# A change to a kernel

A Trainium2 kernel in Tile for eight cores. Each change is traced through the code before it is run; then its result is given, and at the end why.

## The inputs

From the reference program:

~~~python
D_MODEL = 2048
BATCH = 1
SEQ = 256
DEPTH = 1
CHUNK = 64
HEAD_DIM = 64
SWA_HEADS = (D_MODEL // 2) // HEAD_DIM
SWA_KV_HEADS = 2
SWA_GROUP = SWA_HEADS // SWA_KV_HEADS
WINDOW = 128
WINDOW_CHUNKS = WINDOW // CHUNK
BAND = WINDOW_CHUNKS * CHUNK
SB_HEADS = (D_MODEL // 2) // HEAD_DIM
SB_BLOCK = 128
NUM_BUCKETS = 32
MAX_DISTANCE = 128
W_QA = SWA_HEADS * HEAD_DIM
W_KVA = SWA_KV_HEADS * HEAD_DIM
W_SB = SB_HEADS * HEAD_DIM
MIX_WIDTH = W_QA + W_SB
IN_WIDTH = W_QA + 2 * W_KVA + 3 * W_SB
SPLITS = (W_QA, W_QA + W_KVA, W_QA + 2 * W_KVA, W_QA + 2 * W_KVA + W_SB, W_QA + 2 * W_KVA + 2 * W_SB)
D_FF = -(-8 * D_MODEL // (3 * 256)) * 256
N_MOD = 6
EPS = 1e-6
kernel_name = "hybrid_swa_sink_stickbreak_adaln_block"
_drawn_inputs = setup_float32
def setup_float32(seed: int = 0) -> dict:
    key = jax.random.key(0)
    ks = jax.random.split(key, 20)
    f32 = jnp.float32
    nrm = lambda k, shape, s: jax.random.normal(k, shape, f32) * s
    return {
        "x": nrm(ks[0], (BATCH, SEQ, D_MODEL), 1.0),
        "c": nrm(ks[1], (BATCH, D_MODEL), 1.0),
        "w_ada": nrm(ks[2], (DEPTH, D_MODEL, N_MOD * D_MODEL), 0.5 * D_MODEL ** -0.5),
        "b_ada": nrm(ks[3], (DEPTH, N_MOD * D_MODEL), 0.01),
        "g_mix": 1.0 + nrm(ks[4], (DEPTH, D_MODEL), 0.02),
        "w_in": nrm(ks[5], (DEPTH, D_MODEL, IN_WIDTH), D_MODEL ** -0.5),
        "b_in": nrm(ks[6], (DEPTH, IN_WIDTH), 0.02),
        "rel_bias": nrm(ks[7], (NUM_BUCKETS, SWA_HEADS), 0.5),
        "sinks": nrm(ks[8], (DEPTH, SWA_HEADS), 1.0),
        "g_out_a": 1.0 + nrm(ks[9], (DEPTH, W_QA), 0.02),
        "g_out_b": 1.0 + nrm(ks[10], (DEPTH, W_SB), 0.02),
        "w_o": nrm(ks[11], (DEPTH, MIX_WIDTH, D_MODEL), MIX_WIDTH ** -0.5),
        "b_o": nrm(ks[12], (DEPTH, D_MODEL), 0.02),
        "g_ffn": 1.0 + nrm(ks[13], (DEPTH, D_MODEL), 0.02),
        "w_gate": nrm(ks[14], (DEPTH, D_MODEL, D_FF), D_MODEL ** -0.5),
        "w_up": nrm(ks[15], (DEPTH, D_MODEL, D_FF), D_MODEL ** -0.5),
        "w_down": nrm(ks[16], (DEPTH, D_FF, D_MODEL), D_FF ** -0.5),
        "g_final": 1.0 + nrm(ks[17], (D_MODEL,), 0.02),
    }
def setup_float32(seed=0):
    import zlib
    import numpy as np
    out = dict(_drawn_inputs(seed))
    spreads = {}
    factors = {'b_ada': 3.798,
     'g_mix': 8.0,
     'b_in': 3.714,
     'sinks': 8.0,
     'g_out_a': 8.0,
     'g_out_b': 8.0,
     'b_o': 8.0,
     'g_ffn': 8.0,
     'g_final': 2.838}
    for name, (base, spread) in spreads.items():
        noise = np.random.default_rng([zlib.crc32(name.encode()), seed]).standard_normal(out[name].shape)
        drawn = base * np.exp(spread * noise) if base else spread * noise
        out[name] = __import__('jax').numpy.asarray(drawn.astype(out[name].dtype))
    for name, factor in factors.items():
        out[name] = (out[name] * factor).astype(out[name].dtype)
    return out
def setup_inputs():
    return {k: jnp.asarray(v).astype(jnp.bfloat16) for k, v in setup_float32(0).items()}
~~~

## The kernel

This version passes the check below.

~~~python
import math
import numpy as np
import ml_dtypes
import concourse.bass as bass
from concourse import mybir
BF = mybir.dt.bfloat16
F32 = mybir.dt.float32
F16 = mybir.dt.float16
AF = mybir.ActivationFunctionType
OP = mybir.AluOpType
AX = mybir.AxisListType
ALL = ("core_a", "core_b", "hbm")
EPS = 1e-6
def input_shard_spec():
    return {
        "x": (None, None, ALL),
        "g_mix": (None, ALL),
        "w_in": (None, ALL, None),
        "rel_bias": (None, ALL),
        "sinks": (None, ALL),
        "g_out_a": (None, ALL),
        "g_out_b": (None, ALL),
        "w_o": (None, None, ALL),
        "b_o": (None, ALL),
        "g_ffn": (None, ALL),
        "w_gate": (None, None, ALL),
        "w_up": (None, None, ALL),
        "w_down": (None, ALL, None),
        "g_final": (ALL,),
    }
def t5_bucket(rel):
    n = np.abs(rel)
    nf = np.maximum(n, 1).astype(np.float32)
    scale = np.float32(math.log(128 / 8))
    large = 8 + (np.log(nf / np.float32(8)) / scale * np.float32(8)).astype(np.int32)
    large = np.minimum(large, 15)
    return (rel > 0).astype(np.int32) * 16 + np.where(n < 8, n, large)
def build_consts():
    p = np.arange(128)
    c = {}
    c["ident"] = np.eye(128)
    c["flip"] = np.eye(128)[::-1]
    c["negtri"] = -(p[:, None] > p[None, :]).astype(np.float32)
    z = np.zeros((128, 136))
    z[p, 7 + (p % 16) * 8] = 1
    c["zsel"] = z
    c["ma"] = (p[:, None] // 8 == p[None, :] // 8).astype(np.float32)
    rel = np.arange(320) - 191
    er = np.zeros((32, 320))
    bucket = t5_bucket(rel)
    ok = (rel >= -127) & (rel <= 127)
    er[bucket[ok], np.arange(320)[ok]] = 1
    off, cols = {}, 0
    for k, v in c.items():
        off[k] = (cols, v.shape[1])
        cols += v.shape[1]
    return np.concatenate([c[k] for k in c], axis=1).astype(ml_dtypes.bfloat16), off, er.astype(ml_dtypes.bfloat16)
def kernel(tc, ins, outs):
    nc = tc.nc
    G = [list(range(8))]
    cnp, coff, enp = build_consts()
    cdram = nc.inline_tensor(cnp, name="consts")
    edram = nc.inline_tensor(enp, name="buckets")
    ET = mybir.EngineType
    from contextlib import ExitStack
    with ExitStack() as es:
        es.enter_context(tc.manual_schedule())
        sb = es.enter_context(tc.sbuf_pool(name="sb", bufs=1))
        pp = es.enter_context(tc.psum_pool(name="pp", bufs=8))
        dr = es.enter_context(tc.tile_pool(name="dr", bufs=1, space=bass.MemoryType.DRAM))
        sb4 = es.enter_context(tc.sbuf_pool(name="sb4", bufs=5))
        sbs = es.enter_context(tc.sbuf_pool(name="sbs", bufs=3))
        def T(shape, dt, name):
            return sb.tile(shape, dt, name=name)
        def TB(shape, dt, name):
            return sb4.tile(shape, dt, name=name, tag="big")
        def TS(shape, dt, name, tag):
            return sbs.tile(shape, dt, name=name, tag=tag)
        def bank(dt=F32):
            n = 512 if dt == F32 else 1024
            return pp.tile([128, n], dt, name="ps", tag="ps")
        def mm(out, lhsT, rhs, start, stop):
            nc.tensor.matmul(out, lhsT, rhs, start=start, stop=stop, skip_group_check=True)
        cst = T([128, cnp.shape[1]], BF, "cst")
        def C(name, lo=0, hi=None):
            o, n = coff[name]
            return cst[:, o + lo:o + (n if hi is None else hi)]
        ident = C("ident")
        warm = T([128, 512], BF, "warm")
        onesb = warm[:, 0:128]
        er = T([32, 320], BF, "er")
        x_own = T([128, 2, 256], BF, "x_own")
        ccol = T([128, 16], BF, "ccol")
        ada1 = [TB([128, 4, 2, 256], BF, f"ada1{q}") for q in range(4)]
        sbw = es.enter_context(tc.sbuf_pool(name="sbw", bufs=1))
        w_in = sbw.tile([128, 2, 4352], BF, name="w_in", tag="wA")
        ada2 = sbw.tile([128, 16, 3, 256], BF, name="ada2", tag="wbig")
        adag = T([128, 16, 256], BF, "adag")
        w_o = T([128, 16, 256], BF, "w_o")
        rows1 = T([14, 128], BF, "rows1")
        rows2 = T([9, 128], BF, "rows2")
        vrow = T([1, 192], BF, "vrow")
        relb = T([32, 2], BF, "relb")
        sink = T([128, 2], BF, "sink")
        st1_r = T([128, 8, 2], F32, "st1_r")
        rkv = T([128, 8, 256], F16, "rkv")
        rqa = T([128, 8, 256], F16, "rqa")
        rqs = T([128, 8, 256], F16, "rqs")
        rks = T([128, 8, 256], F16, "rks")
        rvs = T([128, 8, 256], F16, "rvs")
        og = [T([128, 8, 260], BF, f"og{t}") for t in range(2)]
        yg = [T([128, 8, 260], BF, f"yg{t}") for t in range(2)]
        x1r = [T([128, 256], BF, f"x1r{t}") for t in range(2)]
        gr = T([128, 256], BF, "gr")
        gt2a = T([128, 8, 256], BF, "gt2a")
        rD = [r[:].bitcast(BF).rearrange("p r f -> p (r f)") for r in (rks, rvs)]
        fin = [rqa[:].bitcast(BF), rqs[:].bitcast(BF)]
        recvs = [r[:] for r in (st1_r, rkv, rqa, rqs, rks, rvs, *og, *yg, *x1r, gr, gt2a)]
        NR = len(recvs)
        cc = es.enter_context(tc.collective(replica_groups=G, shared_outs=recvs, sems=NR + 12))
        sem_iter = iter(cc.sems)
        def bcast(dst, src, **kw):
            sem = next(sem_iter)
            inc = cc.remote_dma_broadcast_einops(dst, src, remote_sem=sem, **kw)
            cc.wait_inc(sem, inc, acquire=[dst])
        def gather(dst, src):
            bcast(dst, src, repeat="R p f -> S p R f")
        def gather_bits(dst, src):
            sem = next(sem_iter)
            I32 = mybir.dt.int32
            inc = cc.remote_dma_broadcast_einops(dst.bitcast(I32), src.bitcast(I32), remote_sem=sem, repeat="R p f -> S p R f")
            cc.wait_inc(sem, inc, acquire=[dst])
        def a2a_tok(dst, src, pat):
            bcast(dst, src, rearrange=pat, sizes={"S": 8})
        winv = ins["w_in"][0].rearrange("(b p) c -> p b c", p=128)
        nc.sync.dma_start(out=w_in[:, 0, 1280:2304], in_=winv[:, 0, 1280:2304])
        spid = nc.sync.partition_id()
        gpid = nc.gpsimd.partition_id()
        nc.scalar.dma_start(out=x_own[:], in_=ins["x"][0].rearrange("(t p) d -> p t d", p=128))
        nc.scalar.dma_start(out=ccol[:], in_=ins["c"][0].rearrange("(p k) -> p k", p=128))
        nc.scalar.dma_start(out=relb[:], in_=ins["rel_bias"][:, :])
        nc.scalar.dma_start(out=er[:], in_=edram[:, :])
        nc.scalar.dma_start(out=cst[:], in_=cdram[:, :])
        nc.scalar.preload_act_table_set("natural_log_exp_and_others")
        nc.vector.memset(warm[:], 1.0)
        wps = bank()
        def warm_up(n):
            for i in range(n):
                mm(wps[:], warm[:, 0:128], warm[:], True, True)
        warm_up(8)
        qaZ = T([128, 2, 256], F16, "qaZ")
        qsZ = T([128, 2, 256], F16, "qsZ")
        nc.vector.memset(qaZ[:], 0.0)
        nc.vector.memset(qsZ[:], 0.0)
        pn = T([128, 2, 2, 256], F16, "pn")
        nc.vector.memset(pn[:, 1, :, 0:64], 0.0)
        onesf = T([128, 128], F32, "onesf")
        nc.vector.memset(onesf[:], 1.0)
        nhalf = T([128, 2], F32, "nhalf")
        nc.vector.memset(nhalf[:], -0.5)
        epsc = T([128, 1], F32, "epsc")
        nc.vector.memset(epsc[:], EPS)
        st1 = T([128, 2], F32, "st1")
        for t in range(2):
            junk = TS([128, 256], F32, f"junkx{t}", "junk")
            nc.vector.scalar_tensor_tensor(out=junk[:], in0=x_own[:, t, :], scalar=1.0, in1=x_own[:, t, :], op0=OP.mult, op1=OP.mult, accum_out=st1[:, t:t + 1])
        cact = T([128, 16], F16, "cact")
        ce = T([128, 16], F32, "ce")
        nc.scalar.activation(out=ce[:], in_=ccol[:], func=AF.Exp, scale=-1.0)
        nc.vector.tensor_scalar(ce[:], ce[:], 1.0, None, OP.add)
        nc.vector.reciprocal(out=ce[:], in_=ce[:])
        nc.vector.tensor_tensor(out=cact[:], in0=ce[:], in1=ccol[:], op=OP.mult)
        cactf = T([128, 16], F32, "cactf")
        nc.vector.tensor_tensor(out=cactf[:], in0=ce[:], in1=ccol[:], op=OP.mult)
        ones16 = T([128, 128], F16, "ones16")
        nc.vector.memset(ones16[:], 1.0)
        hist = []
        depth = [4]
        SYNC = mybir.DependencyInfo(mybir.DependencyClass.Sync, mybir.DependencyReason.DATA)
        def ld(out, in_):
            i = nc.sync.dma_start(out=out, in_=in_)
            if len(hist) >= depth[0]:
                tc.add_manual_dep(i.ins, hist[-depth[0]].ins.name, SYNC, reason="prefetch depth")
            hist.append(i)
        adav = ins["w_ada"][0].rearrange("(p k) (j c) -> p k j c", p=128, j=6)
        for q in range(4):
            for j in range(2):
                ld(ada1[q][:, :, j, :], adav[:, 4 * q:4 * q + 4, j, bass.ds(spid * 256, 256)])
        trow = T([1, 320, 2], BF, "trow")
        for h in range(2):
            ps = bank()
            mm(ps[0:1, 0:320], relb[:, h:h + 1], er[:], True, True)
            nc.vector.tensor_copy(out=trow[:, :, h], in_=ps[0:1, 0:320])
        warm_up(3)
        skew = dr.tile([640], BF, name="skew")
        nc.sync.dma_start(out=skew[:].rearrange("(p f) -> p f", p=1), in_=trow[:].rearrange("p u h -> p (u h)"))
        for lo, hi in ((1280, 2304), (2304, 3328), (1024, 1280), (0, 1024), (3328, 4352)):
            if hi - lo > 256:
                for b in range(2):
                    if lo != 1280 or b:
                        ld(w_in[:, b, lo:hi], winv[:, b, lo:hi])
            else:
                ld(w_in[:, :, lo:hi], winv[:, :, lo:hi])
                bsk = T([128, 192, 2], BF, "bsk")
                nc.sync.dma_start(out=bsk[:].rearrange("p k h -> p (k h)"), in_=bass.AP(skew[:].tensor, skew[:].offset, [[2, 128], [1, 384]]))
        def ld_ada2(j):
            for q in range(4):
                ld(ada2[:, 4 * q:4 * q + 4, j, :], adav[:, 4 * q:4 * q + 4, 2 + j, bass.ds(spid * 256, 256)])
        def r2(ap):
            return ap.rearrange("o (b p) -> (o b) p", p=128)
        gq = nc.gpsimd
        badv = ins["b_ada"][0].rearrange("(j c) -> j c", j=6)
        gq.dma_start(out=rows1[0:2, :], in_=r2(ins["g_mix"][:, :]))
        for b in range(2):
            gq.dma_start(out=rows1[2 + 6 * b:8 + 6 * b, :], in_=badv[:, bass.ds(gpid * 256 + 128 * b, 128)])
        gather(st1_r[:], st1[:])
        kv = gpid // 4
        bq = ins["b_in"][0]
        b3 = bq[1280:4352].rearrange("(j c) -> j c", j=3)
        gq.dma_start(out=rows2[0:3, :], in_=b3[:, bass.ds(gpid * 128, 128)])
        gq.dma_start(out=rows2[3:4, :], in_=ins["b_in"][:, bass.ds(gpid * 128, 128)])
        gq.dma_start(out=rows2[4:5, 0:64], in_=ins["b_in"][:, bass.ds(kv * 64 + 1024, 64)])
        gq.dma_start(out=rows2[4:5, 64:128], in_=ins["b_in"][:, bass.ds(kv * 64 + 1024, 64)])
        gq.dma_start(out=vrow[:, 0:64], in_=ins["b_in"][:, bass.ds(kv * 64 + 1152, 64)])
        gq.dma_start(out=vrow[:, 64:192], in_=ins["b_in"][:, bass.ds(gpid * 128 + 3328, 128)])
        gq.dma_start(out=rows2[5:6, :], in_=ins["g_out_a"][:, :])
        gq.dma_start(out=rows2[6:7, :], in_=ins["g_out_b"][:, :])
        gq.dma_start(out=rows2[7:9, :], in_=r2(ins["g_ffn"][:, :]))
        gq.dma_start(out=sink[:], in_=ins["sinks"][:, :].to_broadcast([128, 2]))
        bo_row = T([1, 256], BF, "bo_row")
        gq.dma_start(out=bo_row[:], in_=ins["b_o"][:, :])
        gsend = T([128, 256], BF, "gsend")
        gt2 = T([128, 256], BF, "gt2")
        grow = T([1, 256], BF, "grow")
        gq.dma_start(out=grow[:], in_=ins["b_ada"][:, bass.ds(gpid * 256 + 5 * 2048, 256)])
        def late_small():
            gq.dma_start(out=gsend[:], in_=ins["g_final"][:].unsqueeze(0).to_broadcast([128, 256]))
        def cast(src, dt, name):
            t = T([128, 128], dt, name)
            nc.vector.tensor_copy(out=t[:], in_=src)
            return t
        ident16 = cast(ident, F16, "ident16")
        negtri16 = cast(C("negtri"), F16, "negtri16")
        negones16 = T([128, 128], F16, "negones16")
        nc.vector.memset(negones16[:], -1.0)
        mneg = T([128, 128], BF, "mneg")
        nc.vector.tensor_tensor(out=mneg[:], in0=C("negtri"), in1=ident, op=OP.subtract)
        nc.vector.tensor_scalar(mneg[:], mneg[:], 30000.0, None, OP.mult)
        selk = T([128, 2, 64], F16, "selk")
        nc.vector.tensor_copy(out=selk[:], in_=C("ident", 0, 64).unsqueeze(1).to_broadcast([128, 2, 64]))
        identf = cast(ident, F32, "identf")
        maf = cast(C("ma"), F32, "maf")
        def rstd_of(ssq, n, name, w):
            ms = T([128, w], F32, name + "_ms")
            r = T([128, w], F32, name + "_r")
            nc.vector.tensor_scalar(ms[:], ssq, 1.0 / n, EPS, OP.mult, OP.add)
            nc.gpsimd.tensor_tensor(out=r[:], in0=ms[:], in1=nhalf[:, 0:w], op=OP.pow)
            return r
        def rstd_act(ssq, n, name, w):
            r = T([128, w], F32, name + "_r")
            nc.scalar.activation(out=r[:], in_=ssq, func=AF.Ln, scale=1.0 / n, bias=epsc[:, 0:1])
            nc.scalar.activation(out=r[:], in_=r[:], func=AF.Exp, scale=-0.5)
            return r
        def bcast_cols(r, name):
            d = TS([128, 2, 128], BF, name + "_d", "junk")
            nc.vector.tensor_scalar(d[:, 0, :], identf[:], r[:, 0:1], None, OP.mult)
            nc.vector.scalar_tensor_tensor(out=d[:, 1, :], in0=identf[:], scalar=r[:, 0:1], in1=d[:, 0, :], op0=OP.mult, op1=OP.subtract)
            ps = bank()
            for i in range(2):
                mm(ps[:, 0:128], onesb, d[:, i, :], i == 0, i == 1)
            o = T([128, 128], F32, name + "_b")
            nc.scalar.copy(out=o[:], in_=ps[:, 0:128])
            return o
        ssx = T([128, 2], F32, "ssx")
        nc.vector.tensor_reduce(out=ssx[:], in_=st1_r[:].rearrange("p r s -> p s r"), axis=AX.X, op=OP.add)
        rx = rstd_act(ssx[:], 2048, "rx", 2)
        xn = T([128, 2, 256], F16, "xn")
        for t in range(2):
            nc.vector.tensor_scalar(xn[:, t, :], x_own[:, t, :], rx[:, t:t + 1], None, OP.mult)
        mp1 = bank()
        def mod1(q, j):
            for b in range(2):
                for k in range(4 * q, 4 * q + 4):
                    mm(mp1[:, 2 * j + b:2 * j + b + 1], ada1[q][:, k - 4 * q, j, 128 * b:128 * b + 128], cact[:, k:k + 1], q == 0 and j == 0 and b == 0 and k == 0, k == 15)
        for q in range(2):
            for j in range(2):
                mod1(q, j)
                warm_up(1)
        xnp = bank(F16)
        for t in range(2):
            for b in range(2):
                nc.tensor.transpose(xnp[:, b * 256 + t * 128:b * 256 + t * 128 + 128], xn[:, t, b * 128:b * 128 + 128], ident16[:])
        c1p = bank(BF)
        nc.tensor.transpose(c1p[:, 0:14], rows1[:], ident[0:14, 0:14])
        cv1 = T([128, 14], F32, "cv1")
        nc.vector.tensor_copy(out=cv1[:], in_=c1p[:, 0:14])
        for q in range(2, 4):
            for j in range(2):
                mod1(q, j)
                warm_up(1 if q + j < 4 else 4)
        sh1 = T([128, 2], F32, "sh1")
        A1 = T([128, 2], F32, "A1")
        bad = cv1[:, 2:14].rearrange("p (b j) -> p j b", j=6)
        nc.vector.tensor_tensor(out=sh1[:], in0=mp1[:, 0:2], in1=bad[:, 0, :], op=OP.add)
        nc.vector.tensor_tensor(out=A1[:], in0=mp1[:, 2:4], in1=bad[:, 1, :], op=OP.add)
        nc.vector.scalar_tensor_tensor(out=A1[:], in0=A1[:], scalar=1.0, in1=cv1[:, 0:2], op0=OP.add, op1=OP.mult)
        hT = T([128, 2, 256], F16, "hT")
        for b in range(2):
            nc.vector.tensor_scalar(hT[:, b, :], xnp[:, b * 256:b * 256 + 256], A1[:, b:b + 1], sh1[:, b:b + 1], OP.mult, OP.add)
        bm = T([128, 2, 192], BF, "bm")
        for h in range(2):
            nc.gpsimd.tensor_copy(out=bm[:, h, :], in_=bsk[:, :, h])
        nc.gpsimd.memset(bm[0:64, :, 0:64], -1e30)
        nc.gpsimd.memset(bm[64:128, :, 128:192], -1e30)
        ev = [0]
        def evac(out, in_):
            ev[0] += 1
            if ev[0] % 2 == 1:
                return nc.vector.tensor_copy(out=out, in_=in_)
            return nc.scalar.copy(out=out, in_=in_)
        PROJ = {"qa": 0, "qs": 1280, "ks": 2304, "vs": 3328}
        PDST = {"qa": rqa, "qs": rqs, "ks": rks, "vs": rvs}
        stile = {}
        def proj(nm, parts=range(4)):
            base = PROJ[nm]
            if nm not in stile:
                stile[nm] = TB([128, 8, 256], F16, "s" + nm)
            s = stile[nm]
            for i in parts:
                ps = bank()
                for u in range(2):
                    for b in range(2):
                        c0 = base + 128 * (2 * i + u)
                        mm(ps[:, 256 * u:256 * u + 256], w_in[:, b, c0:c0 + 128], hT[:, b, :], u == 0 and b == 0, b == 1)
                last = evac(s[:, 2 * i:2 * i + 2, :].rearrange("p s f -> p (s f)"), ps[:])
            if i == 3:
                bcast(PDST[nm][:], s[:], rearrange="R p S f -> S p R f")
            return last
        proj("qs")
        proj("ks", (0, 1))
        wkv = T([128, 2, 2, 128], BF, "wkv")
        for j in range(2):
            nc.vector.tensor_copy(out=wkv[:, :, :, 64 * j:64 * j + 64], in_=w_in[:, :, 1024 + 128 * j:1152 + 128 * j].rearrange("p b (h c) -> p b h c", h=2))
        proj("ks", (2, 3))
        skv = TB([128, 8, 256], F16, "skv")
        kvs = T([128, 2, 256], F16, "kvs")
        ps = bank()
        for h in range(2):
            for b in range(2):
                mm(ps[:, 256 * h:256 * h + 256], wkv[:, b, h, :], hT[:, b, :], h == 0 and b == 0, b == 1)
        evac(kvs[:, 0, :], ps[:, 0:256])
        evac(kvs[:, 1, :], ps[:, 256:512])
        for h in range(2):
            nc.vector.tensor_copy(out=skv[:, 4 * h:4 * h + 4, :], in_=kvs[:, h, :].unsqueeze(1).to_broadcast([128, 4, 256]))
        bcast(rkv[:], skv[:], rearrange="R p S f -> S p R f")
        proj("qa")
        gate_ins = proj("vs")
        c2p = bank(BF)
        nc.tensor.transpose(c2p[:, 0:9], rows2[:], ident[0:9, 0:9])
        cv2 = T([128, 9], F32, "cv2")
        nc.vector.tensor_copy(out=cv2[:], in_=c2p[:, 0:9])
        q8 = T([128, 2], F32, "q8")
        for i in range(2):
            nc.vector.tensor_scalar(q8[:, i:i + 1], cv2[:, 3 * i:3 * i + 1], 0.125, None, OP.mult)
        def mod_mm(src, ps=None, ks=range(16)):
            first = ps is None
            if first:
                ps = bank()
            for b in range(2):
                for k in ks:
                    mm(ps[:, b:b + 1], src[:, k, 128 * b:128 * b + 128], cact[:, k:k + 1], first and b == 0 and k == 0, k == 15)
            return ps
        def mod_add(ps, j, name):
            o = T([128, 2], F32, name)
            nc.vector.tensor_tensor(out=o[:], in0=ps[:, 0:2], in1=bad[:, j, :], op=OP.add)
            return o
        def mod_col(src, j, name):
            return mod_add(mod_mm(src), j, name)
        def mod_rows(src, j, name, out, acc=None):
            ps = mod_mm(src, acc)
            yield
            col = mod_add(ps, j, name + "_c")
            d = TS([128, 2, 128], out.dtype, name + "_d", "junk")
            for b in range(2):
                nc.gpsimd.tensor_scalar(d[:, b, :], ident, col[:, b:b + 1], None, OP.mult)
            yield
            ps = bank()
            mm(ps[:, 0:256], onesb, d[:].rearrange("p w f -> p (w f)"), True, True)
            nc.scalar.copy(out=out, in_=ps[:, 0:256])
            yield
        def psum_sum(lhsT, r, ps):
            for R in range(8):
                mm(ps[:, 0:256], lhsT, r[:, R, :], R == 0, R == 7)
        def tree(r):
            for n in (4, 2, 1):
                nc.vector.tensor_tensor(out=r[:, 0:n, :], in0=r[:, 0:n, :], in1=r[:, n:2 * n, :], op=OP.add)
        def zero_padded_q(dst, r, col, act):
            ps = bank()
            psum_sum(ident, r, ps)
            if act:
                for h in range(2):
                    p = slice(64 * h, 64 * h + 64)
                    nc.scalar.activation(out=dst[p, h, :], in_=ps[p, 0:256], func=AF.Identity, bias=q8[p, col // 3:col // 3 + 1], scale=0.125)
            else:
                for h in range(2):
                    p = slice(64 * h, 64 * h + 64)
                    nc.vector.tensor_scalar(dst[p, h, :], ps[p, 0:256], cv2[p, col:col + 1], 0.125, OP.add, OP.mult)
        depth[0] = 4
        after_vs = len(hist)
        ld_ada2(0)
        tc.add_manual_dep(hist[after_vs].ins, gate_ins.ins.name, SYNC, reason="exchanges first")
        wov = ins["w_o"][0].rearrange("(k p) c -> p k c", p=128)
        for q in range(4):
            ld(w_o[:, 4 * q:4 * q + 4, :], wov[:, 4 * q:4 * q + 4, :])
        tree(rkv)
        zero_padded_q(qsZ, rqs, 0, True)
        ps = bank()
        psum_sum(ident, rks, ps)
        ksT = T([128, 256], F16, "ksT")
        nc.scalar.activation(out=ksT[:], in_=ps[:, 0:256], func=AF.Identity, bias=cv2[:, 1:2])
        ps = bank()
        mm(ps[:, 0:256], selk[:].rearrange("p g c -> p (g c)"), rkv[:, 0, :], True, True)
        kkT = T([128, 256], F16, "kkT")
        nc.vector.tensor_scalar(kkT[:], ps[:, 0:256], cv2[:, 4:5], None, OP.add)
        zero_padded_q(qaZ, rqa, 3, False)
        az, zs, ls, sp = [], [], [], []
        def logits(t):
            nb = t + 1
            z = bank()
            for h in range(2):
                for kb in range(nb):
                    o = (h * nb + kb) * 128
                    mm(z[:, o:o + 128], ksT[:, 128 * kb:128 * kb + 128], qsZ[:, h, 128 * t:128 * t + 128], h == 0 and kb == 0, kb < t)
                    if kb == t:
                        mm(z[:, o:o + 128], ident, mneg[:], False, True)
            az.append(T([128, 256 * nb], F32, f"az{t}"))
            zs.append(z)
        def log_abs(t):
            e, z, n = az[t], zs[t], 256 * (t + 1)
            nc.scalar.activation(out=e[:], in_=z[:, 0:n], func=AF.Abs)
        def log_soft(t):
            e = az[t]
            nc.scalar.activation(out=e[:], in_=e[:], func=AF.Exp, scale=-1.0)
            nc.scalar.activation(out=e[:], in_=e[:], func=AF.Ln, bias=1.0)
        def softplus(t):
            for _ in softplus_parts(t):
                pass
        def softplus_parts(t):
            n = 256 * (t + 1)
            w = T([128, n], F16, f"sp{t}")
            nc.vector.scalar_tensor_tensor(out=w[:], in0=zs[t][:, 0:n], scalar=0.0, in1=az[t][:], op0=OP.max, op1=OP.add)
            yield
            u = T([128, n], F16, f"ls{t}")
            nc.vector.scalar_tensor_tensor(out=u[:], in0=zs[t][:, 0:n], scalar=0.0, in1=az[t][:], op0=OP.min, op1=OP.subtract)
            sp.append(w)
            ls.append(u)
            yield
        logits(0)
        log_abs(0)
        log_soft(0)
        logits(1)
        at = [None, None]
        def stick(t):
            nb = t + 1
            n = 256 * nb
            spv = sp[t][:].rearrange("p (h b f) -> p h b f", h=2, b=nb)
            ps = bank()
            mm(ps[:, 0:n], ident16[:], ls[t][:], True, False)
            for h in range(2):
                for kb in range(nb):
                    o = (h * nb + kb) * 128
                    mm(ps[:, o:o + 128], negtri16[:], spv[:, h, kb, :], False, kb == t)
                    if kb < t:
                        mm(ps[:, o:o + 128], negones16[:], spv[:, h, t, :], False, True)
            a = T([128, n], F16, f"a{t}")
            nc.scalar.activation(out=a[:], in_=ps[:, 0:n], func=AF.Exp)
            at[t] = a[:].rearrange("p (h b f) -> p h b f", h=2, b=nb)
        negsink = T([128, 2], F32, "negsink")
        nc.vector.tensor_scalar(negsink[:], sink[:], -1.0, None, OP.mult)
        sinkf = T([128, 2], F32, "sinkf")
        nc.vector.tensor_copy(out=sinkf[:], in_=sink[:])
        soft = [None, None]
        WIN = ((128, 0, 64), (192, 64, 0))
        lps = [None, None]
        def win_logits(t):
            nk, k0, c0 = WIN[t]
            lp = lps[t] = bank()
            for h in range(2):
                o = lp[:, 256 * h:256 * h + nk]
                mm(o, qaZ[:, h, 128 * t:128 * t + 128], kkT[:, k0:k0 + nk], h == 0, False)
            for h in range(2):
                mm(lp[:, 256 * h:256 * h + nk], C("flip"), bm[:, h, c0:192], False, True)
        def win_soft(t):
            nk, k0, c0 = WIN[t]
            lv = lps[t][:].rearrange("p (h k) -> p h k", h=2)[:, :, 0:nk]
            mx = T([128, 2], F32, f"mx{t}")
            nc.vector.tensor_reduce(out=mx[:], in_=lv, axis=AX.X, op=OP.max)
            nm = T([128, 2], F32, f"nm{t}")
            nc.vector.scalar_tensor_tensor(out=nm[:], in0=mx[:], scalar=-1.0, in1=negsink[:], op0=OP.mult, op1=OP.min)
            yield
            den = T([128, 2], F32, f"den{t}")
            es_ = T([128, 2], F32, f"es{t}")
            pf = T([128, 2, 192], F16, f"pf{t}")
            for h in range(2):
                nc.scalar.activation(out=pf[:, h, 0:nk], in_=lv[:, h, :], func=AF.Exp, bias=nm[:, h:h + 1], accum_out=den[:, h:h + 1])
            sd = T([128, 2], F32, f"sd{t}")
            nc.vector.tensor_tensor(out=sd[:], in0=sinkf[:], in1=nm[:], op=OP.add)
            nc.scalar.activation(out=es_[:], in_=sd[:], func=AF.Exp)
            soft[t] = (den, es_, pf)
            yield
        def normalize(t):
            nk, k0, c0 = WIN[t]
            den, es_, pf = soft[t]
            rd = T([128, 2], F32, f"rd{t}")
            nc.vector.tensor_tensor(out=rd[:], in0=den[:], in1=es_[:], op=OP.add)
            nc.vector.reciprocal(out=rd[:], in_=rd[:])
            nc.vector.tensor_scalar(pn[:, t, 0, k0:k0 + nk], pf[:, 0, 0:nk], rd[:, 0:1], None, OP.mult)
            nc.vector.tensor_scalar(pn[:, t, 1, k0:k0 + nk], pf[:, 1, 0:nk], rd[:, 1:2], None, OP.mult)
        vps = [None, None]
        vv = [None, None]
        def v_sum(tt):
            ps = vps[tt] = bank()
            mm(ps[:, 0:64], rkv[:, 0, 128 * tt:128 * tt + 128], ident[:, 64:128], True, False)
            for R in range(8):
                mm(ps[:, 64:192], rvs[:, R, 128 * tt:128 * tt + 128], ident, False, False)
            mm(ps[:, 0:192], onesb[0:1, :], vrow[:], False, True)
        def v_copy(tt):
            vv[tt] = T([128, 192], F16, f"vv{tt}")
            (nc.scalar.copy if tt else nc.vector.tensor_copy)(out=vv[tt][:], in_=vps[tt][:, 0:192])
        win_logits(0)
        soft0 = win_soft(0)
        next(soft0)
        softplus(0)
        log_abs(1)
        next(soft0)
        v_sum(0)
        win_logits(1)
        stick(0)
        v_copy(0)
        v_sum(1)
        normalize(0)
        log_soft(1)
        osend = [T([128, 260], BF, f"osend{t}") for t in range(2)]
        sqs = {}
        def probs_t(t):
            nb = t + 1
            tp = bank(F16)
            for h in range(2):
                for kb in range(nb):
                    o = (h * nb + kb) * 128
                    nc.tensor.transpose(tp[:, o:o + 128], pn[:, t, h, 128 * kb:128 * kb + 128], ident16[:])
            pT = T([128, 2, nb, 128], F16, f"pT{t}")
            nc.vector.tensor_copy(out=pT[:].rearrange("p h b f -> p (h b f)"), in_=tp[:, 0:256 * nb])
            return pT
        vsl = lambda kb, h: vv[kb][:, 64 + 64 * h:128 + 64 * h]
        val = lambda kb, h: vv[kb][:, 0:64]
        def attn_v(t, w1, w0):
            nb = t + 1
            ps = [bank(), bank()]
            for which, v, w in ((1, vsl, w1), (0, val, w0)):
                for h in range(2):
                    for kb in range(nb):
                        mm(ps[which][64 * h:64 * h + 64, 0:128], v(kb, h), w[:, h, kb, :], kb == 0, kb == nb - 1)
            sq = sqs[t] = T([128, 256], BF, f"sq{t}")
            nc.scalar.activation(out=sq[:, 128:256], in_=ps[1][:, 0:128], func=AF.Square)
            nc.scalar.mul(out=osend[t][:, 128:256], in_=ps[1][:, 0:128], mul=cv2[:, 6:7])
            raw = T([128, 128], F16, f"raw{t}")
            nc.vector.tensor_copy(out=raw[:], in_=ps[0][:, 0:128])
            nc.vector.tensor_tensor(out=sq[:, 0:128], in0=raw[:], in1=raw[:], op=OP.mult)
            nc.vector.tensor_scalar(osend[t][:, 0:128], raw[:], cv2[:, 5:6], None, OP.mult)
        def o_send(t):
            stp = lps[t][:, 510:512]
            for w in (1, 0):
                mm(stp[:, w:w + 1], sqs[t][:, 128 * w:128 * w + 128], onesb[:, 0:1], False, True)
            i = nc.vector.tensor_copy(out=osend[t][:, 256:260].bitcast(F32), in_=stp)
            gather_bits(og[t][:], osend[t][:])
            return i
        gt1 = T([128, 256], F16, "gt1")
        pT0 = probs_t(0)
        soft1 = win_soft(1)
        next(soft1)
        attn_v(0, at[0], pT0)
        next(soft1)
        send0 = o_send(0)
        softplus(1)
        gt1_fill = mod_rows(ada2[:, :, 0, :], 2, "gt1", gt1[:], lps[0][:, 508:510])
        next(gt1_fill)
        next(gt1_fill)
        v_copy(1)
        stick(1)
        normalize(1)
        pT1 = probs_t(1)
        attn_v(1, at[1], pT1)
        depth[0] = 3
        gated = len(hist)
        ld_ada2(2)
        tc.add_manual_dep(hist[gated + 1].ins, send0.ins.name, SYNC, reason="exchanges first")
        ld_ada2(1)
        ysend = [T([128, 260], BF, f"ysend{t}") for t in range(2)]
        for b in range(2):
            nc.gpsimd.memset(ysend[0][:, 129 * b + 128:129 * b + 129], 0.0)
        x1t, wps_o = [], []
        def wo_mm(t, lo, hi):
            if lo == 0:
                wps_o.append((bank(), bank()))
            for i in range(lo, hi):
                w, R = divmod(i, 8)
                mm(wps_o[t][w][:, 0:256], og[t][:, R, 128 * w:128 * w + 128], w_o[:, i, :], R == 0, R == 7)
        ros = []
        def wo_stats(t):
            so = T([128, 2], F32, f"so{t}")
            nc.vector.tensor_reduce(out=so[:], in_=og[t][:, :, 256:260].bitcast(F32).rearrange("p r s -> p s r"), axis=AX.X, op=OP.add)
            ros.append(rstd_act(so[:], 1024, f"ro{t}", 2))
        def wo_evac(t):
            wp, ro = wps_o[t], ros[t]
            ta = TS([128, 256], F16, f"ta{t}", "junk")
            nc.vector.scalar_tensor_tensor(out=ta[:], in0=wp[0][:, 0:256], scalar=ro[:, 0:1], in1=gt1[:], op0=OP.mult, op1=OP.mult)
            nc.vector.tensor_tensor(out=ta[:], in0=ta[:], in1=xb[:, t, :], op=OP.add)
            tb = TS([128, 256], F16, f"tb{t}", "junk")
            nc.vector.scalar_tensor_tensor(out=tb[:], in0=wp[1][:, 0:256], scalar=ro[:, 1:2], in1=gt1[:], op0=OP.mult, op1=OP.mult)
            x1 = T([128, 256], BF, f"x1_{t}")
            nc.vector.tensor_tensor(out=x1[:], in0=ta[:], in1=tb[:], op=OP.add)
            jk = TS([128, 256], F32, f"jq{t}", "junk")
            nc.scalar.activation(out=jk[:], in_=x1[:], func=AF.Square, accum_out=ysend[t][:, 258:260].bitcast(F32))
            x1t.append(x1)
        def y_scale(t):
            x1 = x1t[t]
            tp = bank(BF)
            for b in range(2):
                nc.tensor.transpose(tp[:, 128 * b:128 * b + 128], x1[:, 128 * b:128 * b + 128], ident)
            nc.vector.tensor_scalar(ysend[t][:, 0:128], tp[:, 0:128], A2[:, 0:1], None, OP.mult)
            i = nc.vector.tensor_scalar(ysend[t][:, 129:257], tp[:, 128:256], A2[:, 1:2], None, OP.mult)
            return i
        wo_mm(0, 0, 4)
        o_send(1)
        next(gt1_fill)
        wo_stats(0)
        xb = TB([128, 2, 256], F16, "xb")
        gbo = T([128, 256], F16, "gbo")
        bop = bank()
        mm(bop[:, 0:256], onesb[0:1, :], bo_row[:], True, True)
        nc.vector.tensor_tensor(out=gbo[:], in0=gt1[:], in1=bop[:, 0:256], op=OP.mult)
        for t in range(2):
            nc.vector.tensor_tensor(out=xb[:, t, :], in0=gbo[:], in1=x_own[:, t, :], op=OP.add)
        wo_mm(0, 4, 16)
        a2p = mod_mm(ada2[:, :, 2, :])
        wo_evac(0)
        A2 = mod_add(a2p, 4, "A2")
        nc.vector.scalar_tensor_tensor(out=A2[:], in0=A2[:], scalar=1.0, in1=cv2[:, 7:9], op0=OP.add, op1=OP.mult)
        wo_stats(1)
        wo_mm(1, 0, 5)
        y0 = y_scale(0)
        gather_bits(yg[0][:], ysend[0][:])
        wo_mm(1, 5, 16)
        sh2p = mod_mm(ada2[:, :, 1, :], None, range(12))
        mod_mm(ada2[:, :, 1, :], sh2p, range(12, 16))
        wo_evac(1)
        y_scale(1)
        y1 = nc.vector.tensor_tensor(out=ysend[1][:, 0:258].rearrange("p (b f) -> p b f", b=2)[:, :, 128], in0=sh2p[:, 0:2], in1=bad[:, 3, :], op=OP.add)
        gather_bits(yg[1][:], ysend[1][:])
        warm_up(5)
        gv = ins["w_gate"][0].rearrange("(k p) c -> p k c", p=128)
        uv = ins["w_up"][0].rearrange("(k p) c -> p k c", p=128)
        wgu = []
        first_gu = len(hist)
        for c, (lo, n, tag, kq) in enumerate(((0, 256, "wA", 4), (256, 448, "wB", 2))):
            wc = sbw.tile([128, 16, 2 * n], BF, name=f"wgu{c}", tag=tag)
            for q in range(16 // kq):
                if c and q == 4:
                    for a in range(4):
                        ld(adag[:, 4 * a:4 * a + 4, :], adav[:, 4 * a:4 * a + 4, 5, bass.ds(spid * 256, 256)])
                for v, o in ((gv, 0), (uv, n)):
                    ld(wc[:, kq * q:kq * q + kq, o:o + n], v[:, kq * q:kq * q + kq, lo:lo + n])
            wgu.append(wc)
            depth[0] = 4
        tc.add_manual_dep(hist[first_gu].ins, y0.ins.name, SYNC, reason="exchanges first")
        tc.add_manual_dep(hist[first_gu + 2].ins, y1.ins.name, SYNC, reason="exchanges first")
        wrem = sbw.tile([128, 16, 128], BF, name="wrem", tag="wrem")
        def wgu_block(k, j, g):
            if j < 2:
                return wgu[0][:, k, 256 * g + 128 * j:256 * g + 128 * j + 128]
            if j < 5:
                return wgu[1][:, k, 448 * g + 128 * (j - 2):448 * g + 128 * (j - 2) + 128]
            return wrem[:, k, :]
        wd = sbw.tile([128, 6, 2048], BF, name="wd", tag="wbig")
        dv = ins["w_down"][0]
        depth[0] = 4
        for lo, n in ((0, 1024), (1024, 1024)):
            for j in range(6):
                P = 128 if j < 5 else 64
                ld(wd[0:P, j, lo:lo + n], dv[128 * j:128 * j + P, lo:lo + n])
        nc.scalar.preload_act_table_set("silu_and_others")
        bias = T([128, 6, 2], F32, "bias")
        fT = [T([128, 6, 128], BF, f"fT{t}") for t in range(2)]
        for t in range(2):
            nc.gpsimd.memset(fT[t][64:128, 5, :], 0.0)
        gub = {}
        def gu_mm(t, j, ks):
            w = 128 + t
            if (t, j) not in gub:
                gub[t, j] = bank()
            ps = gub[t, j]
            for g in range(2 if j < 5 else 1):
                for k in ks:
                    mm(ps[:, 256 * g:256 * g + w], wgu_block(k, j, g), yg[t][:, k // 2, 129 * (k % 2):129 * (k % 2) + w], g == 0 and k == 0, k == 15)
        def token_scale(t):
            sy = T([128, 1], F32, f"sy{t}")
            nc.vector.tensor_reduce(out=sy[:], in_=yg[t][:, :, 258:260].bitcast(F32).rearrange("p r s -> p s r"), axis=AX.X, op=OP.add)
            return bcast_cols(rstd_of(sy[:], 2048, f"rf{t}", 1), f"rs{t}")
        pend = []
        def gu_flush(n):
            while len(pend) > n:
                t, j, P, gu = pend.pop(0)
                nc.vector.scalar_tensor_tensor(out=fT[t][0:P, j, :], in0=gu[0:P, 1, :], scalar=bias[0:P, j, 1:2], in1=gu[0:P, 0, :], op0=OP.add, op1=OP.mult)
        def gu_evac(t, j):
            ps = gub[t, j]
            if t == 1:
                if j < 5:
                    nc.scalar.copy(out=bias[:, j, :], in_=ps[:].rearrange("p (g f) -> p g f", g=2)[:, :, 128])
                else:
                    nc.scalar.copy(out=bias[:, j, 0:1], in_=ps[:, 128:129])
                    nc.scalar.copy(out=bias[0:64, j, 1:2], in_=ps[64:128, 128:129])
            r = rs[t]
            gu = TS([128, 2, 128], F32, f"gu{t}{j}", "gu")
            if j < 5:
                P = 128
                nc.vector.tensor_tensor(out=gu[:], in0=ps[:].rearrange("p (g f) -> p g f", g=2)[:, :, 0:128], in1=r[:].unsqueeze(1).to_broadcast([128, 2, 128]), op=OP.mult)
            else:
                P = 64
                nc.vector.tensor_tensor(out=gu[0:64, 0, :], in0=ps[0:64, 0:128], in1=r[0:64, :], op=OP.mult)
                nc.vector.tensor_tensor(out=gu[0:64, 1, :], in0=ps[64:128, 0:128], in1=r[64:128, :], op=OP.mult)
            nc.scalar.activation(out=gu[0:P, 0, :], in_=gu[0:P, 0, :], func=AF.Silu, bias=bias[0:P, j, 0:1])
            pend.append((t, j, P, gu))
            gu_flush(1)
        rs = [None, None]
        def c0(t, q):
            for j in (0, 1):
                gu_mm(t, j, range(4 * q, 4 * q + 4))
        c0(0, 0)
        c0(1, 0)
        c0(0, 1)
        rs[0] = token_scale(0)
        c0(1, 1)
        c0(0, 2)
        rs[1] = token_scale(1)
        c0(1, 2)
        for j in (0, 1):
            for t in (1, 0):
                gu_mm(t, j, range(12, 16))
            for t in (1, 0):
                gu_evac(t, j)
        for q in range(8):
            for g in range(2):
                nc.gpsimd.tensor_copy(out=wrem[:, 2 * q:2 * q + 2, 64 * g:64 * g + 64], in_=wgu[1][:, 2 * q:2 * q + 2, 448 * g + 384:448 * g + 448])
        nc.gpsimd.memset(wd[64:128, 5, :], 0.0)
        gacc = T([128, 256], F32, "gacc")
        gacc16 = T([128, 256], F16, "gacc16")
        nc.vector.tensor_scalar(gacc[:], adag[:, 0, :], cactf[:, 0:1], None, OP.mult)
        for k in range(1, 16):
            o = gacc16 if k == 15 else gacc
            nc.vector.scalar_tensor_tensor(out=o[:], in0=adag[:, k, :], scalar=cactf[:, k:k + 1], in1=gacc[:], op0=OP.mult, op1=OP.add)
        for q in range(6):
            for t in (1, 0):
                for j in range(2, 6):
                    gu_mm(t, j, (2 * q, 2 * q + 1))
        for t in (1, 0):
            for j in range(2, 6):
                gu_mm(t, j, range(12, 16))
                gu_evac(t, j)
                if t == 1 and j == 5:
                    gps = bank()
                    mm(gps[:, 0:256], ones16[:], gacc16[:], True, False)
                    mm(gps[:, 0:256], onesb[0:1, :], grow[:], False, True)
                    nc.scalar.copy(out=gt2[:], in_=gps[:, 0:256])
                    gather(gt2a[:], gt2[:])
                    late_small()
        gu_flush(0)
        nc.scalar.preload_act_table_set("natural_log_exp_and_others")
        pD = {t: TB([128, 2048], BF, f"pD{t}") for t in (1, 0)}
        def down(t, n, pieces, mid=None):
            w = 512 // pieces
            for u in range(pieces):
                c = slice(512 * n + w * u, 512 * n + w * u + w)
                ps = bank()
                for j in range(6):
                    mm(ps[:, 0:w], fT[t][:, j, :], wd[:, j, c], j == 0, j == 5)
                    if mid and j == 1:
                        mid()
                nc.vector.tensor_tensor(out=pD[t][:, c], in0=ps[:, 0:w], in1=gt2a[:].rearrange("p r f -> p (r f)")[:, c], op=OP.mult)
        def d_send(t, lo, hi):
            c = slice(lo, hi)
            a2a_tok(rD[t][:, c], pD[t][:, c], "R (S a) f -> S (R a) f")
        def d_sum(t):
            ps = bank()
            mm(ps[:, 0:256], ident, x1r[t][:], True, False)
            for o in range(8):
                mm(ps[:, 0:256], C("zsel", 7 - o, 135 - o), rD[t][:, 256 * o:256 * o + 256], False, o == 7)
            jk = TS([128, 256], F32, f"jk{t}", "junk")
            s2 = T([128, 1], F32, f"s2_{t}")
            nc.scalar.activation(out=jk[:], in_=ps[:, 0:256], func=AF.Square, accum_out=s2[:])
            x2 = T([128, 256], F32, f"x2_{t}")
            nc.vector.tensor_tensor(out=x2[:], in0=ps[:, 0:256], in1=gr[:], op=OP.mult)
            return x2, s2
        def d_rstd(t, s2):
            ps = bank()
            mm(ps[:, 0:1], maf[:], s2[:], True, True)
            return rstd_act(ps[:, 0:1], 2048, f"r2_{t}", 1)
        def d_out(t, x2, r, parts):
            fo = T([128, 256], BF, f"fo{t}")
            nc.scalar.mul(out=fo[:], in_=x2[:], mul=r[:, 0:1])
            w = 128 // parts
            for u in range(parts):
                p = slice(w * u, w * u + w)
                gather(fin[t][p], fo[p])
            for u in range(parts):
                p = slice(w * u, w * u + w)
                (nc.sync, nc.scalar)[u % 2].dma_start(
                    out=outs[0][0][128 * t:128 * t + 128, :].rearrange("(S a) (o f) -> (a o) S f", S=8, o=8)[p],
                    in_=fin[t][p],
                )
        for n in range(4):
            down(1, n, 2 if n == 3 else 1)
            if n:
                d_send(1, 0 if n == 1 else 512 * n, 512 * n + 512)
            if n == 1:
                for u in range(2):
                    a2a_tok(x1r[u][:], x1t[u][:], "R (S a) f -> S (a R) f")
                a2a_tok(gr[:], gsend[:], "R (S a) f -> S (a R) f")
        one = {}
        def sum_one():
            one["x2"], one["s2"] = d_sum(1)
        def rstd_one():
            one["r"] = d_rstd(1, one["s2"])
        down(0, 0, 1)
        down(0, 1, 1, sum_one)
        d_send(0, 0, 1024)
        rstd_one()
        d_out(1, one["x2"], one["r"], 1)
        down(0, 2, 1)
        d_send(0, 1024, 1536)
        down(0, 3, 2)
        d_send(0, 1536, 1792)
        d_send(0, 1792, 2048)
        x2, s2 = d_sum(0)
        d_out(0, x2, d_rstd(0, s2), 4)
~~~

## The check

Each version is built for the chip and then run in the instruction-level simulator with its race detector on. The run must end, and the outputs must be finite and agree with the reference within bounds. A version can fail by a data race, a semaphore race, a deadlock, NaN or inf, wrong values, a read of memory that it has not written, or a refusal by the build. The simulator fills memory that was never written with NaN and refuses most reads of bytes that still belong to an earlier tile. Tile gives a tile its slot at its first write; tiles of one tag take their slots in the order in which the code first writes them, while other ready work may be reordered; a deadlock over slots is found when the kernel is built.

## Change 1, to the kernel above

~~~diff
--- before.py
+++ after.py
@@ -112,12 +112,12 @@
         yg = [T([128, 8, 260], BF, f"yg{t}") for t in range(2)]
         x1r = [T([128, 256], BF, f"x1r{t}") for t in range(2)]
         gr = T([128, 256], BF, "gr")
-        gt2a = T([128, 8, 256], BF, "gt2a")
+        gt2a = rkv[0:1].bitcast(BF)
         rD = [r[:].bitcast(BF).rearrange("p r f -> p (r f)") for r in (rks, rvs)]
         fin = [rqa[:].bitcast(BF), rqs[:].bitcast(BF)]
-        recvs = [r[:] for r in (st1_r, rkv, rqa, rqs, rks, rvs, *og, *yg, *x1r, gr, gt2a)]
+        recvs = [r[:] for r in (st1_r, rkv, rqa, rqs, rks, rvs, *og, *yg, *x1r, gr)]
         NR = len(recvs)
-        cc = es.enter_context(tc.collective(replica_groups=G, shared_outs=recvs, sems=NR + 12))
+        cc = es.enter_context(tc.collective(replica_groups=G, shared_outs=recvs, sems=NR + 13))
         sem_iter = iter(cc.sems)
         def bcast(dst, src, **kw):
             sem = next(sem_iter)
@@ -230,7 +230,7 @@
         bo_row = T([1, 256], BF, "bo_row")
         gq.dma_start(out=bo_row[:], in_=ins["b_o"][:, :])
         gsend = T([128, 256], BF, "gsend")
-        gt2 = T([128, 256], BF, "gt2")
+        gt2 = T([1, 256], BF, "gt2")
         grow = T([1, 256], BF, "grow")
         gq.dma_start(out=grow[:], in_=ins["b_ada"][:, bass.ds(gpid * 256 + 5 * 2048, 256)])
         def late_small():
@@ -666,7 +666,7 @@
         for c, (lo, n, tag, kq) in enumerate(((0, 256, "wA", 4), (256, 448, "wB", 2))):
             wc = sbw.tile([128, 16, 2 * n], BF, name=f"wgu{c}", tag=tag)
             for q in range(16 // kq):
-                if c and q == 4:
+                if c and q == 3:
                     for a in range(4):
                         ld(adag[:, 4 * a:4 * a + 4, :], adav[:, 4 * a:4 * a + 4, 5, bass.ds(spid * 256, 256)])
                 for v, o in ((gv, 0), (uv, n)):
@@ -749,10 +749,10 @@
                 gu_mm(t, j, range(12, 16))
             for t in (1, 0):
                 gu_evac(t, j)
+        nc.gpsimd.memset(wd[64:128, 5, :], 0.0)
         for q in range(8):
             for g in range(2):
                 nc.gpsimd.tensor_copy(out=wrem[:, 2 * q:2 * q + 2, 64 * g:64 * g + 64], in_=wgu[1][:, 2 * q:2 * q + 2, 448 * g + 384:448 * g + 448])
-        nc.gpsimd.memset(wd[64:128, 5, :], 0.0)
         gacc = T([128, 256], F32, "gacc")
         gacc16 = T([128, 256], F16, "gacc16")
         nc.vector.tensor_scalar(gacc[:], adag[:, 0, :], cactf[:, 0:1], None, OP.mult)
@@ -763,17 +763,22 @@
             for t in (1, 0):
                 for j in range(2, 6):
                     gu_mm(t, j, (2 * q, 2 * q + 1))
+        gps = gub[0, 5][0:1, 256:512]
+        mm(gps, ones16[:, 0:1], gacc16[:], False, False)
+        mm(gps, onesb[0:1, 0:1], grow[:], False, True)
+        nc.scalar.copy(out=gt2[:], in_=gps)
+        gather(gt2a, gt2[:])
+        late_small()
+        gt2b = TB([128, 2048], BF, "gt2b")
         for t in (1, 0):
             for j in range(2, 6):
                 gu_mm(t, j, range(12, 16))
                 gu_evac(t, j)
-                if t == 1 and j == 5:
+                if t == 0:
+                    n = j - 2
                     gps = bank()
-                    mm(gps[:, 0:256], ones16[:], gacc16[:], True, False)
-                    mm(gps[:, 0:256], onesb[0:1, :], grow[:], False, True)
-                    nc.scalar.copy(out=gt2[:], in_=gps[:, 0:256])
-                    gather(gt2a[:], gt2[:])
-                    late_small()
+                    mm(gps[:], onesb[0:1, :], gt2a.rearrange("p r f -> p (r f)")[:, 512 * n:512 * n + 512], True, True)
+                    nc.scalar.copy(out=gt2b[:, 512 * n:512 * n + 512], in_=gps[:])
         gu_flush(0)
         nc.scalar.preload_act_table_set("natural_log_exp_and_others")
         pD = {t: TB([128, 2048], BF, f"pD{t}") for t in (1, 0)}
@@ -786,7 +791,7 @@
                     mm(ps[:, 0:w], fT[t][:, j, :], wd[:, j, c], j == 0, j == 5)
                     if mid and j == 1:
                         mid()
-                nc.vector.tensor_tensor(out=pD[t][:, c], in0=ps[:, 0:w], in1=gt2a[:].rearrange("p r f -> p (r f)")[:, c], op=OP.mult)
+                nc.vector.tensor_tensor(out=pD[t][:, c], in0=ps[:, 0:w], in1=gt2b[:, c], op=OP.mult)
         def d_send(t, lo, hi):
             c = slice(lo, hi)
             a2a_tok(rD[t][:, c], pD[t][:, c], "R (S a) f -> S (R a) f")
~~~

### Trace

1. The hunks, in order.
 - `gt2a` becomes `rkv[0:1].bitcast(BF)`, one partition, [1, 8, 256]. It leaves `recvs`, and the semaphore count becomes `NR + 13`.
 - `gt2` shrinks to [1, 256].
 - The `adag` loads move from q == 4 to q == 3 of the second gate/up block.
 - The GpSimd memset of `wd[64:128, 5, :]` moves ahead of the `wrem` copies.
 - The gate row is summed into `gub[0, 5][0:1, 256:512]` before the last k blocks, then copied to `gt2` and gathered. `late_small()` moves with it.
 - `gt2b`, a new [128, 2048] BF tile of tag "big", is filled by four K=1 matmuls in the t == 0 loop.
 - `down` multiplies by `gt2b[:, c]`.

2. Semaphore count. `recvs` was st1_r and the five r tiles (6), og 2, yg 2, x1r 2, gr and gt2a: 14, so 26 semaphores. It is now 13 + 13 = 26. Uses: st1 1, exchanges qs, ks, kv, qa, vs 5, og 2, yg 2, gt2 1, x1r 2, gr 1, d_send(1) 3, d_send(0) 4, d_out(1) 1, d_out(0) 4. That is 26 and one semaphore per transfer, so none is reused.

3. Shape of `gt2a`. `rkv` is [128, 8, 256] F16. Taking partition 0 and reading it as 2-byte BF keeps [1, 8, 256]. The pattern "R p f -> S p R f" with p = 1, f = 256 matches `gt2` [1, 256]. Destinations on a partition subset and on bitcast receive tiles also occur in `gather(fin[t][p], fo[p])`, and `rkv[:]` is still in `shared_outs`.

4. Can a peer's gate row land in `rkv` while this core still uses it? Local uses are `tree(rkv)` on VectorE, the `kkT` matmul reading `rkv[:, 0, :]`, and `v_sum(0)`, `v_sum(1)` on TensorE. A peer sends after its ACT copy of `gps`, which follows its TensorE matmuls into `gps`. Those stand after `c0` and the q loop, which read `yg[1]`, acquired only after every rank's contribution. This core's `ysend[1]` comes from `wo_evac(1)`, which needs matmuls on `og[1]`. Those stand after both `v_sum` calls on TensorE, and the Trainium skill's TensorE page states that matmuls start and complete in program order. `tree` comes before `kkT` by a data dependency. So each use precedes the own yg send, which precedes any peer's gate send. Closed.

5. Does anything read old `rkv` content after the gather? The reads of `rkv` end at `v_sum(1)`; the only later reader is `gt2a` in the four new matmuls, covered by `acquire=[dst]`. Bytes of partition 0: 8 ranks × 512 B = 4096, all of the row, one slot of R per rank. No byte is left unwritten.

6. PSUM for the sum. In the q loop eight banks are taken: t in (1, 0), j in 2..5, with `pp` at 8. A ninth `bank()` there would wait, but the sum takes none: it uses `gub[0, 5]`. For t = 0, j = 5, g runs only over 0 and w = 128, so columns 0:128 are the matmul's; 256:512 are free. Is the first write with start False an addition to stale data? The matmul at q = 0, k = 0 has start True and M = 128. By the Trainium skill's PSUM page it clears the bits of the whole 2 KiB bank over the quadrants written, here all four. No other matmul touches columns 256:512, so their bits are clear: the `ones16[:, 0:1]` matmul overwrites and the `grow` matmul adds. The open sum in 0:128 keeps its bits, as no start flag is given. Bits set on partitions 1 to 31 of 256:512 are never read.

7. Bank conflict: ScalarE reads `gps` while TensorE goes on to `gu_mm(1, 2)`, in another bank. Its next write to this bank is `gu_mm(0, 5, range(12, 16))`; both sides name the same tile, so Tile orders the same-bank pair.

8. Operands. lhsT `ones16[:, 0:1]` is [128, 1] F16 against `gacc16` [128, 256] F16: output [1, 256]. `onesb[0:1, 0:1]` against `grow` [1, 256]: [1, 256]. ScalarE writes 256 BF values into SBUF. The broadcast: `onesb[0:1, :]` [1, 128] against [1, 512], output [128, 512] fp32, one full bank, start True. Both operands start at partition 0.

9. Banks for the broadcast. At t == 0, j = 2, `gps = bank()` comes after all four t = 1 banks have their evacuations issued: `bias` copies and VectorE products, none waiting on later TensorE work. For n = 0, 1, 2, 3 there are four such banks, plus those of t = 0 as they free. The pending `fT` products read the SBUF tile `gu`, not PSUM. No cycle.

10. Can the wait for `gt2a` hang? TensorE waits at n = 0 for all ranks. Each rank's send needs its own `gacc16` (from `adag`, loaded by the sync queue without waiting on this section), its q loop, and an ACT copy that stands before the t = 1 evacuations. Nothing before the send waits for a gate row, so every rank sends.

11. Tag "big", 5 slots of 4096 B: ada1 ×4, sqs, sks, skv, sqa, svs, xb, now gt2b, pD1, pD0. At `gt2b` the earlier tiles are read out: the exchanges long received, xb last used in `wo_evac(1)`. Three live tiles fit five slots. First-write order is gt2b at n = 0, then pD in `down`. Space falls: 4096 B per partition of `gt2a` goes and `gt2b` adds no slot.

12. Columns: n = 0 writes 0:512 and n = 3 writes 1536:2048, so 2048 are filled. `down(1, 3)` in pieces reads 1536:1792 and 1792:2048. Column 256·r + f holds rank r's gate, the same index as the old flattened [8, 256]. Passing BF values through a product with one and back to BF is exact.

13. The moved memset. `wd[64:128, 5, :]` is disjoint from the loads, which take 64 partitions for j = 5. Its slot needs ada2's last reader, the `sh2p` matmuls, long before. GpSimd then does the `wrem` copies as their `wgu[1]` loads arrive; those loads do not depend on GpSimd.

14. The `adag` loads at q == 3 only reorder prefetches. The manual dependencies name `first_gu` and `first_gu + 2`, both in block c = 0, so the indices keep their targets. `adag` has no earlier tenant.

15. Weighing. No fault stands. The riskiest new access is the remote write into `rkv[0:1]`, closed by the chain v_sum, og, yg, then TensorE order before `gps`. Some doubt remains over a one-partition remote broadcast in the builder, on which the Trainium skill does not say anything. The forecast is a pass.

Verdict before the run: it passes the check (chance of passing: 84 in 100).

### Result

The version passed the check.

## Why change 1 passed

A near version deadlocked:

~~~text
concourse.bass_interp.DeadlockException: Deadlock detected!
Tile ps_1369 (needed by I-1370, InstMatmult from kernel.py::83) is waiting for a slot of tag 'ps' (without tag= or offset=, a tile's tag is its name) of pool 'pp' (bufs=8); all of that tag's slots are held by ps_1193, ps_1198, ps_1203, ps_1208, ps_1211, ps_1216, ps_1221, ps_1226.
If the tiles on a line above must be live at the same time, raise bufs= for their tag or give some of them another tag.
Core 0, ins I-1371, InstMatmult from kernel.py::83 deadlocked waiting for instruction I-1370, InstMatmult from kernel.py::83 to start in instruction I-1371
[cut]
~~~

From that version to this one:

~~~diff
--- before.py
+++ after.py
@@ -764,8 +764,8 @@
                 for j in range(2, 6):
                     gu_mm(t, j, (2 * q, 2 * q + 1))
-        gps = bank()
-        mm(gps[0:1, 0:256], ones16[:, 0:1], gacc16[:], True, False)
-        mm(gps[0:1, 0:256], onesb[0:1, 0:1], grow[:], False, True)
-        nc.scalar.copy(out=gt2[:], in_=gps[0:1, 0:256])
+        gps = gub[0, 5][0:1, 256:512]
+        mm(gps, ones16[:, 0:1], gacc16[:], False, False)
+        mm(gps, onesb[0:1, 0:1], grow[:], False, True)
+        nc.scalar.copy(out=gt2[:], in_=gps)
         gather(gt2a, gt2[:])
         late_small()
~~~

The place that could break most easily is PSUM. `pp` has `bufs=8`, and the q loop over `t in (1, 0)` and `j in range(2, 6)` opens eight `gub` tiles. None is freed until its `gu_evac`, which follows `gu_mm(t, j, range(12, 16))`.

The near version asked for a ninth tile there, with `gps = bank()`. Its message says `ps_1369`, needed by `I-1370`, waits for a slot of tag 'ps' while eight named tiles hold them all. Those eight are the q-loop tiles, and `I-1370` is the first `gps` matmul. The names step by 5, 5, 5, 3, 5, 5, 5, which is one tile and four matmuls for `j` below 5 and one tile and two matmuls for `j` = 5, and the five later passes of 28 matmuls end just before 1369. The matmuls that would free a slot come later on TensorE, so the wait never ends. Tile's slots, as the message prints them, decide this. It is found while building, so no program reaches a chip.

This version uses `gub[0, 5][0:1, 256:512]` and needs no ninth slot. Sharing is safe because tile (0, 5) has only g = 0 and w = 128, so columns 256:512 are free. Its k = 0 matmul, with start True and 128 output partitions, clears the written-bits of the whole bank over all four quadrants (the Trainium skill's PSUM page). With start False, `ones16[:, 0:1]` then overwrites and `grow` adds, while the open sum in 0:128 keeps its bits.

The trace in hindsight. The forecast was right. Step 6 decided it. It counts eight banks held after the q loop, says a ninth `bank()` would wait, and shows that the sum takes none. It also shows why start False still begins from a clean row. The near version's message confirms the first half: eight holders and a ninth tile waiting. Step 4 closes the other real risk, a peer's early write into `rkv`, through v_sum, og, yg and the `gps` order.



The result settles the doubt left in step 15: the builder and simulator accept the one-partition broadcast into `rkv[0:1]`. Behaviour on a chip is not run.

To carry over. When a matmul into a new PSUM tile is added between the first and last k blocks of open accumulations, count the PSUM tiles of its tag still held against that tag's `bufs`. If it shares an open bank instead, with `skip_group_check=True` as in `mm` here, check that its columns are unused and that an earlier start in that bank, over the same quadrants, cleared their written-bits.
